# A change to a kernel

A Trainium2 kernel in raw Bass. Each change is traced through the code before it is run; then its result is given, and at the end why.

## The inputs

From the reference program:

~~~python
D_MODEL = 1024
BATCH = 1
SEQ = 1024
DEPTH = 2
N_META = 16
CONV_WIDTH = 4
NORM_EPS = 1e-6
RG_WIDTH = 2 * D_MODEL
RG_BLOCK = 256
RG_BLOCKS = RG_WIDTH // RG_BLOCK
RG_C = 8.0
DN_HEAD_DIM = 128
DN_QK_HEADS = D_MODEL // DN_HEAD_DIM
DN_V_HEADS = 2 * DN_QK_HEADS
DN_QK_WIDTH = DN_QK_HEADS * DN_HEAD_DIM
DN_V_WIDTH = DN_V_HEADS * DN_HEAD_DIM
DN_CONV_CH = 2 * DN_QK_WIDTH + DN_V_WIDTH
DN_PROJ = DN_CONV_CH + DN_V_WIDTH + 4 * DN_V_HEADS
CHUNK = 64
N_A_LAYERS = (DEPTH + 1) // 2
N_B_LAYERS = DEPTH // 2
kernel_name = "hybrid_rglru_gdn_meta_encoder"
_drawn_inputs = setup_inputs
def setup_inputs(seed: int = 0) -> dict:
    key = jax.random.key(seed)
    ks = jax.random.split(key, 16)
    nrm = jax.random.normal
    f32 = jnp.float32
    a0 = jax.random.uniform(ks[8], (N_A_LAYERS, 2, RG_WIDTH), f32, 0.9, 0.999)
    dt = jax.random.uniform(ks[13], (N_B_LAYERS, 2, DN_V_HEADS), f32, 0.001, 0.1)
    return {
        "x": nrm(ks[0], (BATCH, SEQ, D_MODEL), f32),
        "meta_tokens": nrm(ks[1], (N_META, D_MODEL), f32),
        "norm_w": 1.0 + 0.1 * nrm(ks[2], (DEPTH, 2, D_MODEL), f32),
        "rg_w_in": nrm(ks[3], (N_A_LAYERS, D_MODEL, 2 * RG_WIDTH), f32) * D_MODEL ** -0.5,
        "rg_conv_w": nrm(ks[4], (N_A_LAYERS, CONV_WIDTH, RG_WIDTH), f32) * CONV_WIDTH ** -0.5,
        "rg_conv_b": 0.01 * nrm(ks[5], (N_A_LAYERS, RG_WIDTH), f32),
        "rg_gate_w": nrm(ks[6], (N_A_LAYERS, 2, 2, RG_BLOCKS, RG_BLOCK, RG_BLOCK), f32) * RG_BLOCK ** -0.5,
        "rg_gate_b": 0.1 * nrm(ks[7], (N_A_LAYERS, 2, 2, RG_BLOCKS, RG_BLOCK), f32),
        "rg_lambda": jnp.log(a0) - jnp.log1p(-a0),
        "rg_w_out": nrm(ks[9], (N_A_LAYERS, RG_WIDTH, D_MODEL), f32) * RG_WIDTH ** -0.5,
        "dn_w_in": nrm(ks[10], (N_B_LAYERS, D_MODEL, DN_PROJ), f32) * D_MODEL ** -0.5,
        "dn_conv_w": nrm(ks[11], (N_B_LAYERS, CONV_WIDTH, DN_CONV_CH), f32) * CONV_WIDTH ** -0.5,
        "dn_a_log": jnp.log(jax.random.uniform(ks[12], (N_B_LAYERS, 2, DN_V_HEADS), f32, 1.0, 16.0)),
        "dn_dt_bias": jnp.log(jnp.expm1(dt)),
        "dn_norm_w": 1.0 + 0.1 * nrm(ks[14], (N_B_LAYERS, DN_HEAD_DIM), f32),
        "dn_w_out": nrm(ks[15], (N_B_LAYERS, DN_V_WIDTH, D_MODEL), f32) * DN_V_WIDTH ** -0.5,
    }
def setup_inputs(seed=0):
    import zlib
    import numpy as np
    out = dict(_drawn_inputs(seed))
    spreads = {}
    factors = {}
    for name, (base, spread) in spreads.items():
        noise = np.random.default_rng([zlib.crc32(name.encode()), seed]).standard_normal(out[name].shape)
        drawn = base * np.exp(spread * noise) if base else spread * noise
        out[name] = __import__('jax').numpy.asarray(drawn.astype(out[name].dtype))
    for name, factor in factors.items():
        out[name] = (out[name] * factor).astype(out[name].dtype)
    return out
~~~

## The kernel

This version passes the check below. Parts that the changes do not touch are left out, as marked.

~~~python
import math
from contextlib import ExitStack
import numpy as np
import concourse.bass as bass
from concourse import mybir
F32 = mybir.dt.float32
F32R = mybir.dt.float32r
ALU = mybir.AluOpType
ACT = mybir.ActivationFunctionType
P = 128
D = 1024
KT = D // P
SEQ, META = 1024, 16
T = SEQ + META
CH = 104
NC = T // CH
# ... lines 17 to 23 left out
QK_HEADS = 8
V_HEADS = 16
# ... lines 26 to 31 left out
class Phase(ExitStack):
# ... lines 33 to 59 left out
    def __exit__(self, *exc):
        self.programs.__exit__(*exc)
        if exc[0] is None:
            with self.nc.Block() as block:
                @block.gpsimd
                def _(e):
# ... lines 66 to 74 left out
    def __init__(self, sem, per=0, start=1, ahead=0, given=0):
        self.sem, self.per, self.start, self.ahead, self.given = sem, per, start, ahead, given
    def at(self, n, k):
        return n * self.per + (self.start + self.ahead + k)
def build(nc, x, meta_tokens, norm_w, rg_w_in, rg_conv_w, rg_conv_b, rg_gate_w, rg_gate_b, rg_lambda,
          rg_w_out, dn_w_in, dn_conv_w, dn_a_log, dn_dt_bias, dn_norm_w, dn_w_out, out):
    with ExitStack() as top:
# ... lines 82 to 91 left out
        qk_dram = nc.dram_tensor("qk_scratch", (2 * QK_HEADS, P, T), F32, kind="Internal").ap()
        z_dram = nc.dram_tensor("z_scratch", (V_HEADS, P, T), F32, kind="Internal").ap()
        krow_dram = nc.dram_tensor("krow_scratch", (QK_HEADS, CH, NC * P), F32, kind="Internal").ap()
        vrow_dram = nc.dram_tensor("vrow_scratch", (QK_HEADS, CH, NC * 2 * P), F32, kind="Internal").ap()
        ps = top.enter_context(nc.psum_tensor("ps", [P, 8, 512], F32))
        c = {
            "ident": sb(top, "ident", [P, P]),
            "ones": sb(top, "ones", [P, P]),
            "upto": sb(top, "upto", [CH, 2, CH]),
            "after": sb(top, "after", [CH, 2, CH]),
# ... lines 102 to 114 left out
        with ExitStack() as s:
            yhi, ylo = tiles(sb(s, "rg_yhi", [P, KT, T], F32R)), twin(s, "rg_ylo", [P, KT, T])
# ... lines 117 to 131 left out
        with ExitStack() as s2:
# ... lines 133 to 138 left out
            with ExitStack() as s:
                room = weight_room(sb, s, "dn")
                yhi, ylo = (tiles(sb(s, name, [P, KT, T], F32R)) for name in ("dn_yhi", "dn_ylo"))
# ... lines 142 to 145 left out
                              "hi": sb(s4, "ab_hi", [P, KT, 4 * V_HEADS], F32R),
# ... lines 147 to 157 left out
def setup(nc, sb, ps, c, x, meta_tokens, norm_w, rg_conv_w, rg_conv_b, rg_gate_b, rg_lambda,
          dn_conv_w, dn_norm_w, ht):
    with Phase(nc) as s:
# ... lines 161 to 165 left out
        sem = lambda n: s.semaphore(n)
# ... lines 167 to 173 left out
        def _(e):
# ... lines 175 to 197 left out
        def _(e):
# ... lines 199 to 242 left out
        def _(e):
# ... lines 244 to 269 left out
        def _(e):
# ... lines 271 to 283 left out
        def _(e):
# ... lines 285 to 328 left out
def norms(nc, sb, ps, c, tag, h_dram, yt, ysum, post, pre, yhi, ylo, out=None, h=None, ab=None, first=None,
          lead=None):
    par = c["par"]
    with Phase(nc) as s:
# ... lines 333 to 340 left out
        sem = lambda n: s.semaphore(tag + n)
        h_in = [sem(f"h_in{k}") for k in range(KT)]
        squared, summed, ln_done, rn_done = sem("squared"), sem("summed"), sem("ln"), sem("rn")
        added, scaled, stored, hi_done, lo_done = (sem(x) for x in ("added", "scaled", "stored", "hi", "lo"))
# ... lines 345 to 352 left out
        def _(e):
# ... lines 354 to 388 left out
        def _(e):
            for r, src in enumerate(rounds):
# ... lines 391 to 402 left out
                if src is ht:
                    for k in range(KT):
                        e.wait_ge(scaled, k + 1)
                        e.activation(yhi[k], tmp[:, k % TMP, :], ACT.Copy).then_inc(hi_done, 1)
# ... lines 407 to 414 left out
        def _(e):
# ... lines 416 to 425 left out
            if ab:
                _, whi, wlo = lead[0]
# ... lines 428 to 430 left out
                for k in range(KT):
                    e.wait_ge(lo_done, k + 1)
                    for b, (t0, tn) in AB_PIECES:
                        o = ps[0:4 * V_HEADS, b, 0:tn]
                        e.matmul(o, ab["hi"][:, k, :], yhi[k][:, t0:t0 + tn], start=(k == 0), stop=False)
                        e.matmul(o, ab["hi"][:, k, :], ylo[k][:, t0:t0 + tn], start=False, stop=False)
                        e.matmul(o, ab["lo"][:, k, :], yhi[k][:, t0:t0 + tn], start=False, stop=(k == KT - 1))
                    cols = slice(k * P, (k + 1) * P)
                    for b, (t0, tn) in enumerate(EVEN):
                        o = ps[:, b, 0:tn]
                        e.matmul(o, whi[:, 0, cols], yhi[k][:, t0:t0 + tn], start=(k == 0), stop=False)
                        e.matmul(o, whi[:, 0, cols], ylo[k][:, t0:t0 + tn], start=False, stop=False)
                        e.matmul(o, wlo[:, 0, cols], yhi[k][:, t0:t0 + tn], start=False, stop=(k == KT - 1))
            if out is not None:
                for k in range(NC):
# ... lines 446 to 448 left out
                    for b in range(KT):
                        ins = e.transpose(ps[0:CH, 4 + 2 * (k % 2) + b // 4, (b % 4) * P:(b % 4 + 1) * P],
                                          ht[:, b, k * CH:(k + 1) * CH], c["ident"][:, :])
                    ins.then_inc(turned, 1)
        @block.vector
        def _(e):
            for r, src in enumerate(rounds):
# ... lines 456 to 466 left out
                else:
                    for k in range(KT + 1):
# ... lines 469 to 473 left out
                        if k:
                            e.wait_ge(hi_done, k)
                            e.tensor_tensor(ylo[k - 1], tmp[:, (k - 1) % TMP, :], yhi[k - 1], ALU.subtract) \
                                .then_inc(lo_done, 1)
        @block.gpsimd
        def _(e):
            if ab:
                e.wait_ge(ab_in, 16)
                e.tensor_copy(ab["hi"][:, :, :], ab["raw"][:, :, :]).then_inc(ab_hi, 1)
                e.wait_ge(ab_hi, 1)
                e.tensor_tensor(ab["lo"][:, :, :], ab["raw"][:, :, :], ab["hi"][:, :, :], ALU.subtract) \
                    .then_inc(ab_lo, 1)
            for j in range(2) if first or lead else ():
                raw, hi, lo = (first or lead)[0]
                e.wait_ge(w_in[j], 16)
                e.tensor_copy(hi[:, j, :], raw[:, j, :]).then_inc(w_hi, 1)
                e.wait_ge(w_hi, j + 1)
                e.tensor_tensor(lo[:, j, :], raw[:, j, :], hi[:, j, :], ALU.subtract).then_inc(w_lo, 1)
# ... lines 492 to 496 left out
class Weights:
    def __init__(self, nc, sb, s, tag, parts, act_units=0, ahead=0, room=None, come=0, given=None):
# ... lines 499 to 501 left out
        self.raw, self.hi, self.lo = room or weight_room(sb, s, tag)
# ... lines 503 to 507 left out
    def load(self, e, n, j, *pairs, gone=0):
        e.wait_ge(self.split.sem, self.split.at(n, j - 1 - gone))
        hold(e, self.passed)
        for view, src in pairs:
            e.dma_start(view(self.raw[:, j % 2, :]), src).then_inc(self.loaded[j % 2].sem, 16)
# ... lines 513 to 517 left out
    def split_unit(self, e, n, j, tile, used, hi_by_act=None, nth=None, gone=0):
# ... lines 519 to 522 left out
        else:
            before = 2 if j >= 4 and self.hi_done.per < len(self.parts) else 0
            hold(e, self.passed)
            e.tensor_copy(self.hi[:, slot, :], self.raw[:, slot, :]).then_inc(self.hi_done.sem, 1)
            e.wait_ge(self.hi_done.sem, self.hi_done.at(n, j + 1 - before - gone))
        e.tensor_tensor(self.lo[:, slot, :], self.raw[:, slot, :], self.hi[:, slot, :], ALU.subtract) \
            .then_inc(self.split.sem, 1)
    def hi_unit(self, e, n, j, tile, used, done, gone=0):
        self.wait_unit(e, n, j, tile, used, gone)
        e.activation(self.hi[:, j % 2, :], self.raw[:, j % 2, :], ACT.Copy).then_inc(done.sem, 1)
def project(e, ps, bank, wt, blocks, moving, first=True, last=True):
    end = len(blocks) - 1
    for k, ((slot, col), (mhi, mlo)) in enumerate(zip(blocks, moving)):
        whi, wlo = wt.hi[:, slot, col:col + P], wt.lo[:, slot, col:col + P]
# ... lines 537 to 548 left out
def conv_taps(e, acc, xpad, weight, sem, n, base, these=(1, 2, 3)):
# ... lines 550 to 553 left out
def rg_loop(nc, sb, ps, c, yhi, ylo, room, w_in, gate_w, o_dram, w_out, y, ysum, twin, o_raw):
    with Phase(nc) as s:
        wt = Weights(nc, sb, s, "rg", (1, 1, 2, 2, 1, 1), 2, ahead=2, room=room, come=1)
        (xpad, o1), (xc, o2), (zs, o15) = twin(s, "xpad", [P, 2, T + 4]), twin(s, "xc", [P, 2, T]), twin(s, "zs", [P, 2, T])
# ... lines 558 to 563 left out
        o_rows = [both(o0), both(o1), both(o2), both(xhi), both(xlo), *zip(yhi, ylo), both(o13[:, 1]),
# ... lines 565 to 567 left out
        S = lambda name, per=0, start=1: s.counter("rg_" + name, per, start)
# ... lines 569 to 594 left out
        def _(e):
            cols = w_in[0].rearrange("(k p) m -> p k m", p=P)
            def store(n):
                for t in range(2):
                    e.wait_ge(odone.sem, odone.at(n, t - 1))
                    hold(e, s.passed)
                    e.dma_start(o_dram.rearrange("a p t -> p a t")[:, bass.ds(n * 2 - 2 + t, 1), :],
                                a[:, 0, t:t + 1, :]).then_inc(o_out[t].sem, 16)
            def columns(n, j, at, gone=0):
                wt.load(e, n, j, (lambda r: r.rearrange("p (k m) -> p k m", k=KT),
                                  cols[:, :, bass.ds(at, P)]), gone=gone)
            def turn(n, first, last):
# ... lines 607 to 609 left out
                for i, d in enumerate((1, 0)):
                    src = gate_w[0, d].rearrange("g n (t p) m -> p g (n t) m", p=P)
                    wt.load(e, n, G0 + i, *[
                        (lambda r, g=g: r.rearrange("p (g t m) -> p g t m", g=2, t=2)[:, g],
                         src[:, g, bass.ds(n * 2, 2), :]) for g in range(2)], gone=gone)
# ... lines 615 to 618 left out
            def out_columns(n, j):
                wo.load(e, n, j, (lambda r: r.rearrange("p (k m) -> p k m", k=OPU),
                                  out_cols[:, j, :, bass.ds(n * 2 * P, 2 * P)]))
            def load(*ks):
                for k in ks:
                    e.dma_start(o_src[k], o_dram[k]).then_inc(o_in[k], 16)
# ... lines 625 to 631 left out
            load(0, 1)
            e.wait_ge(wt.split.sem, wt.split.at(LAST, Z0 + 1 - 2))
            out_columns(0, 0)
            e.wait_ge(v_done.sem, v_done.at(LAST, 4))
            load(2)
            e.wait_ge(tile.sem, tile.at(LAST, 8))
            load(3, 4)
            e.wait_ge(wt.split.sem, wt.split.at(LAST, Z1 + 1 - 2))
            out_columns(0, 1)
            e.wait_ge(tile.sem, tile.at(LAST, 10))
            load(5, 6, 7, 8)
            out_columns(0, 2)
            load(9, 10, 11, 12)
            e.wait_ge(scan.sem, scan.at(LAST, 2))
            load(13)
# ... lines 647 to 651 left out
        def _(e):
            e.memset(xpad[:, :, 0:1], 0.0)
            e.memset(xpad[:, :, T + 1:T + 4], 0.0).then_inc(pad_done.sem, 1)
            def x_unit(n, t):
                e.wait_ge(xtile.sem, xtile.at(n, t + 1))
                wt.split_unit(e, n, X0 + t, tile, t - 1)
# ... lines 658 to 662 left out
            def last_gates(i):
                wt.wait_unit(e, LAST, G0 + i, tile, i - 1, 2)
                e.tensor_copy(wt.hi[:, i, :], wt.raw[:, i, :]).then_inc(gate_hi.sem, 1)
                wt.split_unit(e, LAST, G0 + i, tile, i - 1, gate_hi, i, 2)
            def turn(n, more, last):
                gone = 2 if last else 0
                for i in range(0 if last else 2):
                    wt.split_unit(e, n, G0 + i, xtile, 2 + i + 1, gate_hi, i, gone)
                wt.split_unit(e, n, Z0, tile, 4, gone=gone), wt.split_unit(e, n, Z1, tile, 8, gone=gone)
# ... lines 672 to 702 left out
        def _(e):
            rows = [(yhi[k], ylo[k]) for k in range(KT)]
            conv = [(xhi[:, i, :], xlo[:, i, :]) for i in range(2)]
            def columns(n, j, done, gone=0):
                e.wait_ge(wt.split.sem, wt.split.at(n, j + 1 - gone))
                project(e, ps, 3 * (j % 2), wt, [(j % 2, k * P) for k in range(KT)], rows).then_inc(done.sem, 1)
            def turn(n, last):
# ... lines 710 to 715 left out
                for q in range(8):
                    i, g, t = q // 4, q // 2 % 2, q % 2
                    if q % 4 == 0:
                        e.wait_ge(wt.split.sem, wt.split.at(n, G0 + i + 1 - gone))
# ... lines 720 to 725 left out
                    project(e, ps, 3 * (q % 2), wt, [(i, g * 512 + k * 256 + t * P) for k in range(2)],
# ... lines 727 to 775 left out
        def _(e):
            e.wait_ge(pad_done.sem, pad_done.at(0, 1))
            pick = lambda n, src, k: src.rearrange("p (a t) -> p a t", t=WT)[:, 0:k, bass.ds(n * 2, 2)] \
# ... lines 779 to 805 left out
            def turn(n, last):
                gone = 2 if last else 0
                def z(t):
                    e.wait_ge(tile.sem, tile.at(n, 9 + t))
                    e.wait_ge(odone.sem, odone.at(n, 0))
                    for src, dst in even_parts(ps, 3 * t, zs[:, t, :]):
# ... lines 812 to 830 left out
                for t in range(0 if last else 2):
                    x_copy(n + 1, t)
                    wt.hi_unit(e, n, G0 + t, xtile, 2 + t + 1, gate_hi, gone)
# ... lines 834 to 873 left out
            with e.Fori(0, KT // 2) as n:
                row = lambda t: y[:, bass.ds(n * 2 + t, 1), :].rearrange("p a t -> p (a t)")
# ... lines 876 to 889 left out
        def _(e):
            def taps_in(n):
                e.wait_ge(taps.sem, taps.at(n, 0))
                taps_of = par[:, 0, A_CONV:A_CONV + 64].rearrange("p (j t) -> p j t", t=WT)
                e.tensor_copy(dpar[:, :, :], taps_of[:, 1:4, bass.ds(n * 2, 2)]).then_inc(dpar_done.sem, 1)
# ... lines 895 to 899 left out
            def turn(n, last):
# ... lines 901 to 905 left out
                def z(t):
                    e.wait_ge(z_tanh.sem, z_tanh.at(n, 2 * t + 2))
                    for src, dst in even_parts(ps, 3 * t, zs[:, t, :]):
# ... lines 909 to 946 left out
                for t in range(2):
                    e.wait_ge(osum.sem, osum.at(n, t + 1))
                    e.scalar_tensor_tensor(a[:, 0, t, :], a[:, 0, t, :], 0.5, zs[:, t, :],
# ... lines 950 to 967 left out
def dn_project(nc, sb, ps, c, t, yhi, ylo, room, w_in, row_consts, rows_dram, qk_dram, krow_dram, vrow_dram, z_dram,
               nq_dram):
    AB, HD = 4 * V_HEADS, 2 * V_HEADS
    with Phase(nc) as s:
        wt = Weights(nc, sb, s, "dn", (1,) * 6, room=room, come=2)
        qk, vo, zs = (sb(s, name, [P, 2, T]) for name in ("p_qk", "p_vo", "p_zs"))
        vrow, krow = sb(s, "p_vrow", [CH, NC, 2, P])[:, :, :, :], sb(s, "p_krow", [CH, NC, P])
# ... lines 975 to 991 left out
        spare_v = vrow.rearrange("p k r m -> p (k r m)")
# ... lines 993 to 998 left out
        sem = lambda n: s.semaphore("ab_" + n)
# ... lines 1000 to 1004 left out
        S = lambda name, per=0, start=1: s.counter("dp_" + name, per, start)
# ... lines 1006 to 1013 left out
        gram, raw_done, gm_done = S("gram", NC), S("raw", NC), S("gm", NC)
# ... lines 1015 to 1023 left out
        dsts = (qk[:, 0, :], qk[:, 1, :], vo[:, 0, :], vo[:, 1, :])
# ... lines 1025 to 1027 left out
        def _(e):
            cols = w_in[0].rearrange("(k p) m -> p k m", p=P)
            gc_rows = rows_dram[1].rearrange("(d h) t -> d h t", d=2)
            def load(n, j):
                wt.load(e, n, j, (lambda r: r.rearrange("p (k m) -> p k m", k=KT),
                                  cols[:, :, bass.ds(n * MUL[j] + OFF[j], P)]))
            def load_decays(n):
# ... lines 1035 to 1037 left out
                for d in range(2):
                    for r in range(2):
                        src = gc_rows[d][bass.ds(n * 2 + r, 1), :].rearrange("r (k i) -> (r k) i", i=CH)
                        e.dma_start(ex[:, :, d, r, :], src.partition_broadcast(CH)).then_inc(ex_in.sem, 16)
            def store_qk(n, i):
                e.wait_ge(normed.sem, normed.at(n, i + 1))
                hold(e, s.passed)
                e.dma_start(qk_dram.rearrange("a p t -> p a t")[:, bass.ds(n * 2 + i, 1), :],
                            qk[:, i:i + 1, :]).then_inc(qk_out[i].sem, 16)
            def store_rows(n, dram, rows, groups, done):
                e.wait_ge(row_done.sem, row_done.at(n, groups))
                hold(e, s.passed)
                e.dma_start(dram.rearrange("n c x -> c n x")[:, bass.ds(n, 1), :], rows).then_inc(done.sem, 16)
            def store_z(n, i):
                e.wait_ge(z_out.sem, z_out.at(n, 2 * i + 2))
                hold(e, s.passed)
                e.dma_start(z_dram.rearrange("a p t -> p a t")[:, bass.ds(n * 2 + i, 1), :],
                            zs[:, i:i + 1, :]).then_inc(z_st[i].sem, 16)
            def store_nq(n, *chunks):
                for k in chunks:
# ... lines 1058 to 1060 left out
                    e.dma_start(nq_dram.rearrange("n k c x -> c n k x")[:, bass.ds(n, 1), k, :],
                                nq[k % RING].rearrange("c d q r i -> c (d q r i)").unsqueeze(1)) \
# ... lines 1063 to 1068 left out
            def turn(n, last, first=False):
                ahead = (lambda j: None) if last else (lambda j: load(n + 1, j))
                if not first:
                    load_decays(n)
                load(n, 4), load(n, 5)
# ... lines 1074 to 1080 left out
                store_rows(n, krow_dram, krow.rearrange("c k m -> c (k m)").unsqueeze(1), 3, krow_out)
# ... lines 1082 to 1087 left out
                store_rows(n, vrow_dram, vrow.rearrange("c k r m -> c (k r m)").unsqueeze(1), 8, vrow_out)
# ... lines 1089 to 1094 left out
            with e.Fori(1, QK_HEADS - 1) as n:
                turn(n, False)
            turn(QK_HEADS - 1, True)
            for done in (*qk_out, *z_st, *nq_out, krow_out, vrow_out):
                e.wait_ge(done.sem, done.at(QK_HEADS, 0))
        @block.gpsimd
        def _(e):
            e.memset(xpad[:, :, 0:1], 0.0)
            e.memset(xpad[:, :, T + 1:T + 4], 0.0).then_inc(pad_done.sem, 1)
            def split(n, j):
                wt.split_unit(e, n, j, tile, j - 1)
            def turn(n, last):
                def strengths(*chunks):
                    for k in chunks:
                        e.wait_ge(nb_done.sem, nb_done.at(n, k + 1))
                        for d in range(2):
                            v = nq[k % RING][:, d, 0]
                            ins = e.tensor_tensor(v, v, bcol[:, d, step_of(k, d), :].unsqueeze(2)
# ... lines 1113 to 1122 left out
            with e.Fori(0, QK_HEADS - 1) as n:
                turn(n, False)
            turn(QK_HEADS - 1, True)
        @block.tensor
        def _(e):
            moving = [(yhi[k], ylo[k]) for k in range(KT)]
            def unit(n, j, between=lambda k: None):
                e.wait_ge(wt.split.sem, wt.split.at(n, j + 1))
                for k in range(KT):
                    ins = project(e, ps, 3 * (j % 2), wt, [(j % 2, k * P)], [moving[k]], k == 0, k == KT - 1)
# ... lines 1133 to 1135 left out
            def sums(n, i, rest):
                if not rest:
                    e.wait_ge(sq_done.sem, sq_done.at(n, i + 1))
                    if i == 0:
                        e.wait_ge(raw_done.sem, raw_done.at(n, 0))
# ... lines 1141 to 1144 left out
                for bank, q in ((6, 2),) if rest else ((6, 0), (7, 1)):
                    t0, tn = PIECES[q]
                    ins = e.matmul(ps[:, bank, 0:tn], c["ones"][:, :], sq[:, i, t0:t0 + tn], start=True, stop=True)
                ins.then_inc(ssum.sem, 1)
            def keys_by_tokens(n, q):
# ... lines 1150 to 1154 left out
                for i in range(min(4, NC - 4 * q)):
                    ins = e.transpose(ps[0:CH, 6 + q % 2, i * P:(i + 1) * P], qk[:, 0, cs(4 * q + i)],
                                      c["ident"][:, :])
                ins.then_inc(turned.sem, 1)
            def values_by_tokens(n, q):
# ... lines 1160 to 1164 left out
                for i in range(4):
                    ins = e.transpose(ps[0:CH, q % 3, i * P:(i + 1) * P], vo[:, i % 2, cs(2 * q + i // 2)],
                                      c["ident"][:, :])
                ins.then_inc(turned.sem, 1)
            def products(n, k):
# ... lines 1170 to 1172 left out
                else:
                    e.wait_ge(raw_done.sem, raw_done.at(n, k - 1))
                e.matmul(ps[0:CH, 7 - k % 2, 0:2 * CH], qk[:, 0, cs(k)], qk[:, :, cs(k)], start=True, stop=True) \
                    .then_inc(gram.sem, 1)
            def strengths_by_tokens():
                e.wait_ge(rows_out, 3)
                for k in range(NC):
                    ins = e.transpose(ps[0:CH, 6 + k // 8, (k % 8) * AB:(k % 8 + 1) * AB],
                                      abrow[:, cs(k)], c["ident"][0:AB, 0:AB])
                ins.then_inc(ab_t, 1)
            def running_sums():
                e.wait_ge(gdone, 1)
                for dd in range(2):
# ... lines 1186 to 1188 left out
                    ins = e.matmul(ps[:, 6 + dd, NC * HD:NC * HD + NC * V_HEADS], c["ones"][0:CH, :], g,
# ... lines 1190 to 1199 left out
            def rows_by_heads(r):
                if r == 0:
                    e.wait_ge(tabs, 9)
                for b in range(2) if r < 2 else (0,):
                    if r:
                        e.wait_ge(row_out, 2 * r - 1 + b)
                    for i in range(CPB):
                        q = 8 * r + CPB * b + i
                        src = gc_tok[:, q, :] if q < NC else eg_tok[:, q - NC, :]
                        ins = e.transpose(ps[0:HD, 6 + b, i * CH:(i + 1) * CH], src, c["ident"][0:CH, 0:CH])
# ... lines 1210 to 1252 left out
                e.wait_ge(x_out.sem, x_out.at(n, 2))
                unit(n, 2, beside_second)
                e.wait_ge(x_out.sem, x_out.at(n, 4))
                if first:
                    e.wait_ge(dve, 8)
                unit(n, 3, beside_third)
                e.wait_ge(x_out.sem, x_out.at(n, 6))
                unit(n, 4, beside_fourth)
                e.wait_ge(x_out.sem, x_out.at(n, 8))
                unit(n, 5, beside_fifth)
# ... lines 1263 to 1268 stand in the diff
            def turn(n, first=False):
                def copy_in(j):
                    e.wait_ge(tile.sem, tile.at(n, j + 1))
                    e.wait_ge(taps.sem, taps.at(n, 3 * (j - 1)))
                    for src, dst in even_parts(ps, 3 * (j % 2), xpad[:, j % 2, 1:T + 1]):
                        e.activation(dst, src, ACT.Copy).then_inc(x_out.sem, 1)
                    e.wait_ge(x_out.sem, x_out.at(n, 2 * j + 2))
                    if j == 0:
                        e.wait_ge(dpar_done.sem, dpar_done.at(n, 3))
                        e.wait_ge(gram.sem, gram.at(n, 0))
# ... lines 1279 to 1288 left out
                def square(i):
# ... lines 1290 to 1293 left out
                    e.activation(sq[:, i, :], qk[:, i, :], ACT.Square, scale=0.5).then_inc(sq_done.sem, 1)
# ... lines 1295 to 1312 left out
                def z(i):
                    e.wait_ge(tile.sem, tile.at(n, i + 5))
                    e.wait_ge(z_st[i].sem, z_st[i].at(n, 0))
                    for src, dst in even_parts(ps, 3 * i, zs[:, i, :]):
                        e.activation(dst, src, ACT.Tanh, scale=0.5).then_inc(z_tanh.sem, 1)
                def keys_out(q):
# ... lines 1319 to 1322 left out
                    e.activation(krow[:, k0:k1, :].rearrange("p a m -> p (a m)"),
                                 ps[0:CH, 6 + q % 2, 0:(k1 - k0) * P], ACT.Copy).then_inc(row_done.sem, 1)
                def values_out(q):
# ... lines 1326 to 1328 left out
                    e.activation(vrow[:, 2 * q:2 * q + 2, :, :].rearrange("p a b m -> p (a b m)"),
                                 ps[0:CH, q % 3, :], ACT.Copy, scale=0.25).then_inc(row_done.sem, 1)
                def products_out(*chunks):
                    for k in chunks:
                        e.wait_ge(gram.sem, gram.at(n, k + 1))
                        e.activation(raw[:, k].rearrange("p q i -> p (q i)"), ps[0:CH, 7 - k % 2, 0:2 * CH],
                                     ACT.Copy).then_inc(raw_done.sem, 1)
# ... lines 1336 to 1403 left out
            with e.Fori(1, QK_HEADS) as n:
                turn(n)
        @block.vector
        def _(e):
            conv_w = par[:, 2, :].rearrange("p (j t) -> p j t", t=32)
            def columns(n):
                e.wait_ge(nt_done.sem, nt_done.at(n, 0))
                e.tensor_copy(gcol[:, :, :, :], t["gc"][:, :, :, bass.ds(n * 2, 2)]).then_inc(cols_done.sem, 1)
                e.tensor_copy(bcol[:, :, :, :], t["beta"][:, :, :, bass.ds(n * 2, 2)]).then_inc(cols_done.sem, 1)
            def swaps():
# ... lines 1414 to 1420 left out
                e.scalar_tensor_tensor(swap, c["ident"][0:CH, 0:CH], -2.0, swap, ALU.mult, ALU.add) \
                    .then_inc(swap_done, 1)
            def inputs():
                e.wait_ge(consts_in, 32)
                e.wait_ge(ab_t, 1)
                for k0, k1 in ((0, 8), (8, NC)):
                    src = ps[0:CH, 6 + k0 // 8, 0:(k1 - k0) * AB].rearrange("p (k m) -> p k m", m=AB)
                    e.tensor_tensor(xa[:, k0:k1, :], src[:, :, 0:HD],
                                    consts[:, 0, :].unsqueeze(1).to_broadcast([CH, k1 - k0, HD]), ALU.add) \
                        .then_inc(dve, 1)
            def strengths():
# ... lines 1432 to 1435 left out
                for dd in range(2):
                    ea = consts[:, 2, dd * V_HEADS:(dd + 1) * V_HEADS].unsqueeze(1).to_broadcast([CH, NC, V_HEADS])
# ... lines 1438 to 1455 left out
            def turn(n, first=False):
                e.tensor_copy(dpar[:, :, 0:1], conv_w[:, :, bass.ds(n + 8, 1)]).then_inc(dpar_done.sem, 1)
                e.tensor_copy(dpar[:, :, 1:2], conv_w[:, :, bass.ds(n, 1)]).then_inc(dpar_done.sem, 1)
                e.tensor_copy(dpar[:, :, 2:4], conv_w[:, :, bass.ds(n * 2 + 16, 2)]).then_inc(dpar_done.sem, 1)
# ... lines 1460 to 1470 left out
                def norm(i):
                    e.wait_ge(rn_done.sem, rn_done.at(n, i + 1))
                    e.tensor_tensor(qk[:, i, :], qk[:, i, :], rn[:, i, :], ALU.mult).then_inc(normed.sem, 1)
                def z(i):
                    e.wait_ge(z_tanh.sem, z_tanh.at(n, 2 * i + 2))
                    for src, dst in even_parts(ps, 3 * i, zs[:, i, :]):
# ... lines 1477 to 1487 left out
                def systems(*chunks):
                    for k in chunks:
                        b = k % 2
                        e.wait_ge(raw_done.sem, raw_done.at(n, k + 1))
# ... lines 1492 to 1495 left out
                        e.tensor_tensor(gm[:, b], raw[:, k].unsqueeze(1).to_broadcast([CH, 2, 2, CH]),
# ... lines 1497 to 1500 left out
                        for q, done in enumerate((nb_done, qkt_done)):
                            e.tensor_tensor(nq[k % RING][:, :, q],
                                            gm[:, b, :, q, :].unsqueeze(2).to_broadcast([CH, 2, 2, CH]),
                                            ex[:, k], ALU.mult).then_inc(done.sem, 1)
                def pairs():
                    e.tensor_tensor(near, raw[:, :, 0, :], t["swap"].unsqueeze(1).to_broadcast([CH, NC, CH]),
# ... lines 1507 to 1510 left out
                    for d in range(2):
                        order = slice(None) if d == 0 else slice(None, None, -1)
                        v = t["pair"][:, d, :, bass.ds(n * 2, 2)]
                        e.tensor_tensor(v, v, next_to[:, order].unsqueeze(2).to_broadcast([CH, NC, 2]), ALU.mult) \
# ... lines 1515 to 1546 left out
            with e.Fori(1, QK_HEADS) as n:
                turn(n)
def dn_chunks(nc, sb, ps, c, tabs, qk_dram, krow_dram, vrow_dram, z_dram, nq_dram, rows_dram, o_dram,
              w_out, placed, base, y, ysum, asq):
    PAIRS = NC // 2
    TURNS = QK_HEADS // 2
# ... lines 1553 to 1558 left out
    with Phase(nc) as s:
# ... lines 1560 to 1565 left out
        krow = sb(s, "krow", [CH, 2, NC, P])
        v_at = (nc.sbuf_base + 31) // 32 * 32
        vrow = sb(s, "vrow", [CH, 2, NC, 2, P])
# ... lines 1569 to 1573 left out
        qk = sb(s, "c_qk", [P, 2, 2, T])
        z_at = (nc.sbuf_base + 31) // 32 * 32
        zs = sb(s, "c_zs", [P, 2, 2, T])
# ... lines 1577 to 1590 left out
        o_rows = {k: [placed(f"dno_{part}{k}", [P, T], at, F32R)[:, :] for part, at in zip(("hi", "lo"), homes[k])]
# ... lines 1592 to 1594 left out
        S = lambda name, per=0, start=1: s.counter("dn_" + name, per, start)
        each = lambda name, k=1: S(name, k * STEPS)
        eye_done, heads = S("eye"), S("heads", 12)
        qk_in, krow_in, vrow_in, z_in = ([S(f"{name}_in{i}", 16, 16) for i in (0, 1)]
                                         for name in ("qk", "krow", "vrow", "z"))
# ... lines 1600 to 1628 left out
        def period(p, steps, pre, inverse, state, finish, final, extra=lambda *_: None):
            lo, hi = steps
            for l in range(SLOTS):
                for g in (2 * p, 2 * p + 1):
                    if lo <= g < hi:
                        inverse(g, l + 1)
                for g in (2 * p + 2, 2 * p + 3):
                    if lo <= g < hi:
                        pre(g, l)
                if l in PIECES_AT:
                    g = 2 * p - 2 + PIECES_AT[l][0]
                    if lo <= g < hi:
                        state(g, PIECES_AT[l][1])
                g = {6: 2 * p - 2, 1: 2 * p - 3}.get(l)
                if g is not None and lo <= g < hi and g % NC >= PAIRS:
# ... lines 1644 to 1647 left out
        def turn(n, last, tables, *parts, extra=lambda *_: None):
# ... lines 1649 to 1651 left out
                period(p, (0, STEPS if last else STEPS + 8), *parts, extra=extra)
        def program(e, tables, make, extra):
            parts = make(0)
            tables(0, 0)
            for p in (-1, 0, 1, 2):
                period(p, (0, 2 * p + 4), *parts)
            with e.Fori(0, TURNS - 1) as n:
                turn(n, False, lambda h: tables(n, h), *make(n))
            turn(LAST, True, lambda h: tables(LAST, h), *make(LAST), extra=extra)
        nothing = lambda *_: None
# ... lines 1662 to 1684 stand in the diff
                e.dma_start(o_dram.rearrange("a p t -> p a t")[:, bass.ds(n * 4 + 2 * h, 2), :], vo[:, h]) \
                    .then_inc(o_out[h].sem, 16)
            def load_systems(n, g):
                if g >= NC:
                    e.wait_ge(om.sem, om.at(n, g - NC + 1))
                hold(e, s.passed)
                for d in range(2):
                    src = nq_dram.rearrange("n k c (d x) -> c n k d x", d=2)
                    e.dma_start(nq[:, g % NC, d].rearrange("c q r i -> c (q r i)").unsqueeze(1),
                                src[:, bass.ds(n * 2 + g // NC, 1), chunk(g, d), d, :]).then_inc(nq_in[g % NC].sem, 16)
            def decay_rows(n, g):
                b = g % 2
                if g >= 2:
                    e.wait_ge(om.sem, om.at(n, g - 1))
                hold(e, s.passed)
                for d in range(2):
                    src = rows[d][bass.ds(n * 4 + g // NC * 2, 2), cs(g, d)]
                    e.dma_start(qd[:, b, 2 * d:2 * d + 2, :], src.partition_broadcast(P)) \
                        .then_inc(c_in[b].sem, 16)
            out_cols = w_out[0].rearrange("(u k p) m -> p u k m", p=P, k=OPU)
            def out_columns(n, j):
                wo.load(e, n, j, (lambda r: r.rearrange("p (k m) -> p k m", k=OPU),
                                  out_cols[:, j, :, bass.ds(n * 2 * P, 2 * P)]))
# ... lines 1708 to 1710 left out
            def turn(n, last):
                for p in range(3, 2 * PAIRS + 3):
                    if p == 8 and not last:
                        store(n, 0)
                        load(n, 2)
# ... lines 1716 to 1721 left out
                        out_rows(0, 1)
                    for g in (2 * p + 4, 2 * p + 5):
                        if not last or g < STEPS:
                            load_systems(n, g)
                    for g in (2 * p, 2 * p + 1):
                        if not last or g < STEPS:
                            decay_rows(n, g)
                    if p == 8 and last:
                        e.wait_ge(om.sem, om.at(LAST, NC + PAIRS))
                        out_rows(2, 3)
# ... lines 1732 to 1746 stand in the diff
            e.wait_ge(tb_done.sem, tb_done.at(LAST, STEPS))
            out_rows(4, 5)
            e.wait_ge(om.sem, om.at(LAST, STEPS))
            e.wait_ge(kt_done.sem, kt_done.at(LAST, STEPS))
            out_rows(6, 7)
            out_columns(0, 2)
            out_rows(8, 9, 10, 11)
            out_columns(0, 3)
            with e.Fori(1, KT // 2) as n:
                for j in range(4):
                    out_columns(n, j)
        @block.gpsimd
        def _(e):
            eye = c["ident"][0:CH, 0:CH].unsqueeze(1).to_broadcast([CH, 4, CH])
            for b in range(2):
                e.tensor_copy(twos[:, b, 0:m4].rearrange("p (m i) -> p m i", m=4), eye).then_inc(eye_done.sem, 1)
            def make(n):
                def pre(g, l):
                    if l != 2 + 2 * (g % 2):
                        return
                    v, eyes = nq[:, g % NC, :, 0], c["ident"][0:CH, 0:CH].unsqueeze(1).unsqueeze(1)
# ... lines 1768 to 1783 left out
                def state(g, piece):
# ... lines 1785 to 1788 left out
                    if g % NC == 0:
                        e.wait_ge(qk_in[i].sem, qk_in[i].at(n, 16 * (g // STEPS + 1)))
                        e.wait_ge(krow_in[i].sem, krow_in[i].at(n, 16 * (g // STEPS + 1)))
                    for d in range(2):
                        ins = e.tensor_tensor(qd[:, b, 2 * d:2 * d + 2, :], qd[:, b, 2 * d:2 * d + 2, :],
                                              qk[:, i, 1, cs(g, d)].unsqueeze(1).to_broadcast([P, 2, CH]),
# ... lines 1795 to 1798 left out
                    for d in range(2):
                        ins = e.tensor_tensor(kt[:, b, 2 * d:2 * d + 2, :],
                                              krow[:, i, chunk(g, d), :].unsqueeze(1).to_broadcast([CH, 2, P]),
                                              head["tail"][:, i, d, g % NC, :].unsqueeze(2).to_broadcast([CH, 2, P]),
                                              ALU.mult)
                    ins.then_inc(kt_done.sem, 1)
                def final(h, l):
# ... lines 1806 to 1810 left out
                    e.wait_ge(z_in[h].sem, z_in[h].at(n, 16))
                    e.tensor_tensor(vo[:, h, :, v], vo[:, h, :, v], zs[:, h, :, v], ALU.mult).then_inc(gated.sem, 1)
                return pre, inverse, state, nothing, final
            def weights(p, l):
                if (p, l) in ((7, 0), (8, 0), (12, 0)):
                    j = (7, 8, 12).index(p)
                    wo.split_unit(e, 0, j, step, j - 1)
            program(e, nothing, make, weights)
            wo.split_unit(e, 0, 3, step, 2)
            with e.Fori(1, KT // 2) as n:
                for j in range(4):
# ... lines 1822 to 1827 stand in the diff
                if m == 0:
                    return e.matmul(ps[0:CH, bank, 0:CH], lhs, rhs, start=True, stop=True)
                o = ps[0:CH, bank, (m - 1) * CH:(m + 1) * CH].rearrange("p (a i) -> p a i", a=2)
                return e.matmul(o, lhs, rhs.unsqueeze(1).to_broadcast([CH, 2, CH]), start=True, stop=True)
            def make(n):
                def inverse(g, l):
                    b, q4 = g % 2, g % 4
                    if l == 1:
                        e.wait_ge(nt_done.sem, nt_done.at(n, 2 * g + 1))
                        e.wait_ge(twos_done.sem, twos_done.at(n, g + 1))
                        if g >= 2:
# ... lines 1839 to 1870 left out
                def state(g, piece):
                    b, i = g % 2, par_of(g)
                    first, final = g % NC == 0, g % NC == NC - 1
                    if piece == 0:
                        if first:
                            return
                        if g % NC == 1:
                            e.wait_ge(qk_in[i].sem, qk_in[i].at(n, 16 * (g // STEPS + 1)))
                        e.wait_ge(snew.sem, snew.at(n, inner(g - 1, False)))
                        e.wait_ge(oacc.sem, oacc.at(n, g))
                        for d in range(2):
                            ins = e.matmul(ps[0:CH, 6, d * 2 * P:(d + 1) * 2 * P], qk[:, i, 0, cs(g, d)],
                                           st[:, b, 2 * d:2 * d + 2, :], start=True, stop=True)
                        ins.then_inc(ksm.sem, 1)
                    elif piece == 1:
                        if first:
                            e.wait_ge(vrow_in[i].sem, vrow_in[i].at(n, 16 * (g // STEPS + 1)))
# ... lines 1888 to 1892 left out
                        for m in range(4):
                            rhs = vrow[:, i, chunk(g, m // 2), m % 2, :] if first else rr[:, m, :]
# ... lines 1895 to 1917 left out
                def finish(g):
                    e.wait_ge(sq_done.sem, sq_done.at(n, late(g)))
                    e.wait_ge(sum_out.sem, sum_out.at(n, late(g) - 2))
                    e.matmul(ps[:, 4 + late(g) % 2, 0:m4], c["ones"][:, :], sq[:, late(g) % 2].rearrange("p a r i -> p (a r i)"),
# ... lines 1922 to 1970 left out
        def _(e):
# ... lines 1972 to 2032 left out
            with e.Fori(0, KT // 2) as n:
                row = lambda t: y[:, bass.ds(n * 2 + t, 1), :].rearrange("p a t -> p (a t)")
# ... lines 2035 to 2048 left out
        def _(e):
            def tables(n, h):
# ... lines 2051 to 2054 left out
                for d in range(2):
                    e.tensor_scalar(head["pair"][:, i, d], tabs["pair"][:, d, :, bass.ds(n * 4 + 2 * h, 2)],
                                    tabs["alone"][:, d:d + 1], None, ALU.add).then_inc(heads.sem, 1)
                for name in ("tail", "gt", "beta", "eg"):
                    src = tabs[name][:, :, :, bass.ds(n * 4 + 2 * h, 2)]
# ... lines 2060 to 2064 left out
            def make(n):
                def pre(g, l):
# ... lines 2067 to 2075 left out
                    e.tensor_tensor(twos[:, b, :].rearrange("p (d x) -> p d x", d=2)[:, :, 0:2 * CH]
                                    .rearrange("p d (r i s) -> p d r i s", r=2, s=2)[:, :, :, :, 0],
                                    c["level_mask"][:, 0, 0, 0:CH:2].unsqueeze(1).unsqueeze(1)
                                    .to_broadcast([CH, 2, 2, CH // 2]),
                                    head["pair"][:, par_of(g), :, g % NC, :].unsqueeze(3)
                                    .to_broadcast([CH, 2, 2, CH // 2]), ALU.mult).then_inc(twos_done.sem, 1)
                def inverse(g, l):
                    b = g % 2
                    Y4 = ps[0:CH, 2 * b, 0:m4].rearrange("p (m i) -> p m i", m=4)
                    eye = c["ident"][0:CH, 0:CH].unsqueeze(1).to_broadcast([CH, 4, CH])
                    if l <= LEVELS + 1:
                        e.wait_ge(ym.sem, ym.at(n, nth(g, l - 1, YS)))
                    if l < LEVELS:
                        e.tensor_tensor(D4(pp[:, b, l % 2, :, :]), D4(Y4),
                                        c["level_mask"][:, l, :, 0:CH].unsqueeze(2).to_broadcast([CH, 2, 2, CH]),
# ... lines 2091 to 2102 left out
                def state(g, piece):
                    b, i, k = g % 2, par_of(g), g % NC
                    if piece == 0 and k:
                        e.wait_ge(ksm.sem, ksm.at(n, inner(g, True)))
                        e.wait_ge(vm.sem, vm.at(n, g))
                        for m in range(4):
                            d, r = m // 2, m % 2
                            ins = e.scalar_tensor_tensor(rr[:, m, :], ps[0:CH, 6, m * P:(m + 1) * P],
                                                         head["eg"][:, i, d, k, r:r + 1],
                                                         vrow[:, i, chunk(g, d), r, :], ALU.mult, ALU.add)
# ... lines 2113 to 2176 left out
~~~

## The check

Each version is built for the chip and then run in the instruction-level simulator with its race detector on. The run must end, and the outputs must be finite and agree with the reference within bounds. A version can fail by a data race, a semaphore race, a deadlock, NaN or inf, wrong values, a read of memory that it has not written, or a refusal by the build. The simulator fills memory that was never written with NaN and refuses most reads of bytes that still belong to an earlier tile.

## Change 1, to the kernel above

~~~diff
--- before.py
+++ after.py
@@ -1263,6 +1263,9 @@
             turn(0, True)
             with e.Fori(1, QK_HEADS) as n:
                 turn(n)
+            e.wait_ge(raw_done.sem, raw_done.at(QK_HEADS, 0))
+            for _ in range(62):
+                e.matmul(ps[:, 6, :], wt.hi[:, 0, 0:P], yhi[0][:, 0:512], start=True, stop=True)
         @block.scalar
         def _(e):
             e.wait_ge(pad_done.sem, pad_done.at(0, 1))
@@ -1662,23 +1665,28 @@
         @block.sync
         def _(e):
             rows = rows_dram[0].rearrange("(d h) t -> d h t", d=2)
-            def load(n, h):
+            def load(n, h, *which):
                 i = h % 2
                 if h >= 2:
                     e.wait_ge(om.sem, om.at(n, (h - 2) * NC + NC))
                     e.wait_ge(kt_done.sem, kt_done.at(n, (h - 2) * NC + NC))
                     e.wait_ge(gated.sem, gated.at(n, (h - 2) * 5 + 5))
                 hold(e, s.passed)
-                e.dma_start(qk[:, i], qk_dram.rearrange("a p t -> p a t")[:, bass.ds(n * 4 + 2 * h, 2), :]) \
-                    .then_inc(qk_in[i].sem, 16)
-                e.dma_start(krow[:, i].rearrange("c k m -> c (k m)").unsqueeze(1),
-                            krow_dram.rearrange("n c x -> c n x")[:, bass.ds(n * 2 + h, 1), :]) \
-                    .then_inc(krow_in[i].sem, 16)
-                e.dma_start(vrow[:, i].rearrange("c k r m -> c (k r m)").unsqueeze(1),
-                            vrow_dram.rearrange("n c x -> c n x")[:, bass.ds(n * 2 + h, 1), :]) \
-                    .then_inc(vrow_in[i].sem, 16)
-                e.dma_start(zs[:, i], z_dram.rearrange("a p t -> p a t")[:, bass.ds(n * 4 + 2 * h, 2), :]) \
-                    .then_inc(z_in[i].sem, 16)
+                which = which or ("qk", "krow", "vrow", "z")
+                if "qk" in which:
+                    e.dma_start(qk[:, i], qk_dram.rearrange("a p t -> p a t")[:, bass.ds(n * 4 + 2 * h, 2), :]) \
+                        .then_inc(qk_in[i].sem, 16)
+                if "krow" in which:
+                    e.dma_start(krow[:, i].rearrange("c k m -> c (k m)").unsqueeze(1),
+                                krow_dram.rearrange("n c x -> c n x")[:, bass.ds(n * 2 + h, 1), :]) \
+                        .then_inc(krow_in[i].sem, 16)
+                if "vrow" in which:
+                    e.dma_start(vrow[:, i].rearrange("c k r m -> c (k r m)").unsqueeze(1),
+                                vrow_dram.rearrange("n c x -> c n x")[:, bass.ds(n * 2 + h, 1), :]) \
+                        .then_inc(vrow_in[i].sem, 16)
+                if "z" in which:
+                    e.dma_start(zs[:, i], z_dram.rearrange("a p t -> p a t")[:, bass.ds(n * 4 + 2 * h, 2), :]) \
+                        .then_inc(z_in[i].sem, 16)
             def store(n, h):
                 e.wait_ge(gated.sem, gated.at(n, 5 * h + 5))
                 hold(e, s.passed)
@@ -1732,15 +1740,18 @@
                 if not last:
                     store(n, 1)
                     load(n, 3)
-            for g in (0, 1):
+            load_systems(0, 0), load_systems(0, 1)
+            load(0, 0, "vrow")
+            decay_rows(0, 0), decay_rows(0, 1)
+            load(0, 0, "qk", "krow")
+            load_systems(0, 2), load_systems(0, 3)
+            decay_rows(0, 2), decay_rows(0, 3)
+            load_systems(0, 4), load_systems(0, 5)
+            decay_rows(0, 4), decay_rows(0, 5)
+            for g in range(6, NC):
                 load_systems(0, g)
-            load(0, 0)
-            for g in range(2, NC):
-                load_systems(0, g)
-            for g in range(6):
-                decay_rows(0, g)
-                if g == 1:
-                    load(0, 1)
+            load(0, 0, "z")
+            load(0, 1)
             with e.Fori(0, TURNS - 1) as n:
                 turn(n, False)
             turn(LAST, True)
@@ -1822,6 +1833,8 @@
                     wo.split_unit(e, n, j, step, j - 1)
         @block.tensor
         def _(e):
+            for _ in range(22):
+                e.matmul(ps[:, 7, 0:P], c["ident"][:, :], c["ones"][:, :], start=True, stop=True)
             e.wait_ge(eye_done.sem, eye_done.at(0, 2))
             MS = (3, 2, 1, 0)
             def widened(bank, m, lhs, rhs):
~~~

### Trace

1. The diff, in order.
 - `dn_project`, tensor: after the last head, a wait on `raw_done.at(QK_HEADS, 0)`, then 62 matmuls into PSUM bank 6, reading `wt.hi` slot 0 and `yhi[0][:, 0:512]`.
 - `dn_chunks`, sync: `load` takes names, so the `qk_in`, `krow_in`, `vrow_in` and `z_in` transfers can be issued separately.
 - `dn_chunks`, sync prologue: new order of `load_systems` (`nq`, `nq_in[g]`), `decay_rows` (`qd`, `c_in[b]`) and `load`.
 - `dn_chunks`, tensor: 22 matmuls into bank 7, columns 0:128, from `ident` and `ones`, ahead of the `eye_done` wait.

2. Does a reader of bank 6 meet the 62 matmuls? `raw_done` has `per` = NC = 10 and `start` 1. The wait is for 8*10 + 1 = 81, which is the starting 1 plus 80 increments from `products_out`. Product k = 9 goes to bank 7 - 9 % 2 = 6, and its ScalarE read carries the last increment. Earlier ScalarE reads of bank 6 stand ahead of it on a queue that the Trainium skill's PSUM page calls strict FIFO. `sums` uses the same `raw_done.at(n, 0)` before it refills banks 6 and 7 for a later head. The printed VectorE reads of bank 6 belong to the first-turn tables. No collision is seen.

3. Are those operands legal and written? `yhi` is F32R and `wt.hi` is the matmul weight that `project` already pairs with it. The output is 512 fp32, one bank. Slot 0 was last written for unit 4 of head 7, and `unit(7, 5)` waited for the split count of unit 5, which comes later on GpSimd. No later split in this phase refills it. The wait can be met, since ScalarE's 80 products need only tensor work issued before it.

4. The 22 matmuls of the next phase: 128 partitions by 128 columns into bank 7, fp32 operands written in `setup`. They are first in the tensor program, so later tensor writes of bank 7 follow in issue order, and a later `start=True` overwrites them. The first use of bank 7 by other engines lies in omitted lines; nothing printed reads it before tensor fills it.

5. The split `load`: for h = 0 and 1 the `om`, `kt_done` and `gated` waits are skipped. The calls `"vrow"`, then `"qk", "krow"`, then `"z"` cover all four transfers for h = 0 once each, and `load(0, 1)` covers h = 1. Each semaphore gets the same 16 per half as before. An empty `which` gives all four names. The counts agree.

6. Now the sync order. Before the change, all ten `load_systems(0, g)` were issued ahead of `decay_rows(0, 2)`. After it:
 - systems 0, 1; vrow; decay 0, 1; qk, krow; systems 2, 3;
 - decay 2, 3;
 - systems 4, 5; decay 4, 5; systems 6 to 9; z; `load(0, 1)`.
 `load_systems` has no `om` wait for g < NC. `decay_rows` has one: `if g >= 2: e.wait_ge(om.sem, om.at(n, g - 1))`. Decay 2 therefore waits for step 0's output matmuls, and decay 3 for `om.at(0, 2)`, step 1's. Sync runs its waits in program order, so systems 4 and 5 are not issued until step 1's `om` has come.

7. Which work does step 1 need, and where does it stand? `program` runs p = -1, 0, 1, 2 with `period(p, (0, 2 * p + 4), *parts)`.
 - p = -1, limit 2: `pre` 0, 1.
 - p = 0, limit 4: `inverse` 0, 1 and `pre` 2, 3.
 - p = 1, limit 6: `inverse` 2, 3, `pre` 4, 5 and `state` with g = 2p - 2 + offset, that is 0 and 1.
 - p = 2, limit 8: `inverse` 4, 5, `pre` 6, 7, `state` 2, 3.
 Steps 0 and 1 are thus computed in the period that also contains `pre` for 4 and 5.

8. Can GpSimd get past `pre(4, ...)`? Its `pre` acts at `l == 2 + 2 * (g % 2)`: slot 2 for g = 4, slot 4 for g = 5. It uses `nq[:, g % NC, :, 0]`, which is `nq[:, 4]`. Those bytes come only from `load_systems(0, 4)`, so a wait on `nq_in[4]` must stand there (omitted lines); without one it would read bytes not yet loaded. In p = 1, slot 2 of GpSimd's program therefore blocks until systems 4 arrive.

9. Does step 1 need GpSimd after slot 2? GpSimd's `state(g, piece)` multiplies `qd[:, b]` and makes `kt[:, b]` for step g, ending in `kt_done`; the output and state matmuls of step 1 need them. The slot map `PIECES_AT` is not printed, so its order has to be inferred. Tensor's `state` has `piece == 0`, `elif piece == 1` and further work after it, and piece 0 of step 1 waits `snew.at(n, inner(g - 1, False))`, the new state of step 0. Each slot holds one piece, since `PIECES_AT[l]` is one pair. Step 0's pieces, three or so, take slots 0, 1, 2 at the earliest, and step 1's begin at 3 or later. The finish slots agree: `{6: 2 * p - 2, 1: 2 * p - 3}` puts the finish of the even step at slot 6 and that of the odd step in slot 1 of the next period, so the odd step lies late in its period. Inside one slot, `pre` is called before `state` as well.

10. Could the earlier decay loads break the ring? Decay 0 and 1 fill `qd[:, 0]` and `qd[:, 1]` with no wait needed. They let step 0 run and `om` reach 2, so decay 2 can be issued. Decay 3 still waits for 3. Step 1's GpSimd work stands behind `pre(4, 2)`, which waits for `nq_in[4]`; that transfer is behind decay 3 on sync. The ring is:
 - sync: decay 3 waits for `om` of step 1;
 - tensor: step 1 waits for GpSimd's `qd` and `kt`;
 - GpSimd: waits for `nq_in[4]`, which sync has yet to issue.
 If step 0's GpSimd piece were also after slot 2, the same ring would already close at decay 2.

11. Is the steady loop different? In `turn`, p = 3 issues systems 10 and 11 before decay 6 and 7, while `pre` in that period needs only 8 and 9. Systems lead `pre` there by a period. The new prologue has no such lead.

12. Weighing: the added matmuls, split transfers and counts close. The prologue closes a ring of waits independent of timing, given the inferred late slot of step 1 on GpSimd. The remaining doubt is the omitted `PIECES_AT`. The forecast is that the run stops in the first periods of `dn_chunks`, with sync, GpSimd and tensor waiting on each other.

Verdict before the run: it deadlocks (chance of passing: 17 in 100).

### Result

The version deadlocked.

~~~text
DeadlockException: Deadlock detected!
simulate(): machine quiescent with 22 timeline(s) still parked — deadlock:
  Core 0: PL waits for SP, SP waits for PE, PE waits for PL.
  The program has branches, so an instruction said to be still to come may never run.
  Core 0: PL is stuck at I-7724 (EventSemaphore, just before kernel.py:1783): dn_nq_in4 (Sem191) is 16 and must be >= 48. SP I-6870 (DMACopy, kernel.py:1701) would add 16, but comes 4 instructions after I-6866, where SP is stuck; 7 more instructions would add to it.
  Core 0: SP is stuck at I-6866 (EventSemaphore, just before kernel.py:1710): dn_om (Sem173) is 2 and must be >= 3. PE I-9058 (Matmult, kernel.py:1929) would add 1, but comes 22 instructions after I-9033, where PE is stuck; 38 more instructions would add to it.
  Core 0: PE is stuck at I-9033 (Matmult, kernel.py:1917): dn_kt (Sem176) is 2 and must be >= 3. PL I-7737 (TensorTensor, kernel.py:1811) would add 1, but comes 9 instructions after I-7724, where PL is stuck; 38 more instructions would add to it.
  Core 0: ACT is stuck at
~~~

## Trying a fix

Step 10 names this ring: SP's decay 3 has `dn_om` 2 of 3, PE has `dn_kt` 2 of 3, PL has `dn_nq_in4` 16 of 48. Decay 4 and 5 ahead of systems 6 repeat the slip. Systems `g + 4` must precede decay `g`, as in `turn`.

~~~diff
--- before.py
+++ after.py
@@ -1745,10 +1745,9 @@
             decay_rows(0, 0), decay_rows(0, 1)
             load(0, 0, "qk", "krow")
-            load_systems(0, 2), load_systems(0, 3)
+            for g in range(2, 8):
+                load_systems(0, g)
             decay_rows(0, 2), decay_rows(0, 3)
-            load_systems(0, 4), load_systems(0, 5)
+            load_systems(0, 8), load_systems(0, 9)
             decay_rows(0, 4), decay_rows(0, 5)
-            for g in range(6, NC):
-                load_systems(0, g)
             load(0, 0, "z")
             load(0, 1)
~~~

`load_systems` needs no `om` below `NC`, so systems 4 to 7 now leave before decay 3 waits, and 8 and 9 before decay 4. GpSimd can pass `pre(4)` and supply step 1's `kt`. Every transfer is still issued once, so the counts stand. The late `z` and `load(0, 1)` wait only for step 3, which does not need them. The remaining risk is a fault in left-out readers or in the 22 matmuls that the deadlock hid; it looks small. Chance of passing: 87 in 100.

The patched version passed the check.

The run confirms that the ring is gone; the patched version was not run on a chip. The patch cures the fault by issue order, with no new wait. "Systems `g + 4` must precede decay `g`" is too strong: `dn_om` reached 2, so decay 2 could pass with only systems 0 to 3 issued. The ring needed systems 4 and 5 ahead of decay 3. The part of the patch for decay 4 and 5 was not run alone. Part of decay 2 and 3's early place is given up.

## Why change 1 failed

A wait blocks everything later in its engine's program, so no load may stand behind a wait whose counter needs that load to advance. The rule comes from the code and the message. The kernel before the change had the same `om` wait, but issued all ten `load_systems` before `decay_rows(0, 2)`. The Trainium skill's DMA page adds that the wait sits on the issuing sequencer, so a chip would hang too (not run).

The trace in hindsight. Steps 6 to 10 decided it, and step 10's ring is the reported one. Step 8's wait on `nq_in[4]` stood in left-out lines; the message confirms it. Step 9 guessed the slot map from "three or so" pieces, and the message confirms that GpSimd's step 1 work lies behind `pre` for step 4. Step 10's alternative, closing already at decay 2, did not happen. Step 11's comparison with `turn` gives the lead that the patched version restores.

To carry over. When loads issued by one engine are reordered, check for each wait placed ahead of a load whether the counter it waits for can advance without that load, following every engine's program order through its lookahead stages.
